# A change to a kernel

A Trainium2 kernel in raw Bass. Each change is traced through the code before it is run; then its result is given, and at the end why.

## The inputs

From the reference program:

~~~python
D_MODEL = 1024
BATCH = 1
SEQ = 512
DEPTH = 1
N_MEM = 256
D_MIX = D_MODEL
D_MLSTM = D_MIX // 2
N_MLSTM_HEADS = 4
MLSTM_HEAD_DIM = D_MLSTM // N_MLSTM_HEADS
MLSTM_CHUNK = 128
CONV_WIDTH = 5
D_GMLP = D_MIX - D_MLSTM
N_GMLP_GROUPS = 4
GMLP_GROUP_DIM = D_GMLP // N_GMLP_GROUPS
GMLP_CHUNK = 128
N_GATES = 4 * N_MLSTM_HEADS
PROJ_COLS = 4 * D_MLSTM + N_GATES + 2 * D_GMLP
N_XATTN_HEADS = 4
XATTN_HEAD_DIM = D_MODEL // N_XATTN_HEADS
N_EXPERT_GROUPS = 4
EXPERTS_PER_GROUP = 8
N_EXPERTS = N_EXPERT_GROUPS * EXPERTS_PER_GROUP
TOP_K_IN_GROUP = 2
D_EXPERT = D_MODEL // 2
MOE_BLOCK = 128
RMS_EPS = 1e-6
LN_EPS = 1e-5
NEG_INIT = -1e30
DEPTH_2 = 2
N_BRANCH = 4
BRANCH_WIDTH = 256
HEAD_DIM = 64
N_HEADS = BRANCH_WIDTH // HEAD_DIM
MLA_Q_RANK = 256
MLA_KV_RANK = 128
MLA_NOPE_DIM = 64
MLA_ROPE_DIM = 32
MLA_V_DIM = BRANCH_WIDTH // N_HEADS
ROPE_BASE = 10000.0
CONV_CH = BRANCH_WIDTH
CONV_WIDTH_2 = 31
FORGET_BIAS_INIT = 3.0
Q_BLOCK = 128
N_GROUPS = 4
TOP_K = 2
def setup_inputs(seed=0):
    out = dict(first_inputs(seed))
    for name, value in second_inputs(seed + 1).items():
        if name != "x":
            out[name + "_2"] = value
    return out
def setup_inputs(seed=0):
    import zlib
    import numpy as np
    out = dict(_drawn_inputs(seed))
    spreads = {}
    factors = {'conv_b': 4.621,
     'ln_v_b': 3.822,
     'b_rg': 3.634,
     'b_re': 4.284,
     'b_gate_2': 8.0,
     'b_forget_2': 64.0,
     'mla_q_norm_2': 8.0,
     'mla_kv_norm_2': 8.0,
     'conv_b_2': 5.443,
     'conv_ln_g_2': 8.0,
     'conv_ln_b_2': 7.07,
     'b_router_group_2': 6.294,
     'b_router_expert_2': 5.291}
    for name, (base, spread) in spreads.items():
        noise = np.random.default_rng([zlib.crc32(name.encode()), seed]).standard_normal(out[name].shape)
        drawn = base * np.exp(spread * noise) if base else spread * noise
        out[name] = jnp.asarray(drawn.astype(out[name].dtype))
    for name, factor in factors.items():
        out[name] = (out[name] * factor).astype(out[name].dtype)
    return out
~~~

## The kernel

This version passes the check below. Parts that the changes do not touch are left out, as marked.

~~~python
from contextlib import ExitStack
import numpy as np
import concourse.bass as bass
from concourse import mybir
from concourse.alu_op_type import AluOpType as ALU
P = 128
F32 = mybir.dt.float32
F32R = mybir.dt.float32r
HI, LO = 0, 1
I32 = mybir.dt.int32
U32 = mybir.dt.uint32
ACT = mybir.ActivationFunctionType
AX_X = mybir.AxisListType.X
BIG = 1e30
D = 1024
S = 512
DC = D // P
TT = S // P
NE = 32
NG = 4
EPG = NE // NG
SLOTS = 64
# ... lines 23 to 30 left out
    def sb(self, name, shape, dtype=F32, side=None):
        return self.stack.enter_context(self.nc.sbuf_tensor(f"{self.name}_{name}", shape, dtype, side=side))
    def sem(self, name):
        handle = self.nc.alloc_semaphore(f"{self.name}_{name}")
        self.sems.append(handle)
        return handle
# ... lines 37 to 44 left out
        self.engine, self.semaphore, self.count = engine, semaphore, 0
# ... lines 46 to 49 left out
def cols(ap, n):
    return ap.unsqueeze(len(ap.shape)).to_broadcast(list(ap.shape) + [n])
class Item:
    def __init__(self, chunk, operands, rows, n, engine, out):
        self.chunk, self.operands, self.rows, self.n, self.engine, self.out = chunk, operands, rows, n, engine, out
WIDTH = 256
FIRST = 4
def dense(nc, name, k, chunks, items, raw_ring=3, side=None, before=None, act_side=None, pe_side=None, banks=8,
          act_item=None, sp_side=None):
    ps = k["ps"]
# ... lines 60 to 62 left out
    nth, counts = [], {"act": 0, "dve": 0}
# ... lines 64 to 178 left out
def by_token(chunk, hT, t, a, b, engine, out, kc=DC):
    return Item(chunk, lambda w: [(hT[:, p, c, t * P:(t + 1) * P], w[:, q, c, a:b]) for c in range(kc) for p, q in PARTS],
                P, b - a, engine, out)
def by_feature(chunk, hT, a, engine, out, n=S, kc=DC):
    return Item(chunk, lambda w: [(w[:, p, c, a:a + P], hT[:, q, c, 0:n]) for c in range(kc) for p, q in PARTS],
                P, n, engine, out)
class TurnSplit:
    def __init__(self, nc, k, tiles, src, dst, n, factor=None, bias=None, spare=None):
        self.nc, self.k, self.tiles, self.src, self.dst, self.n, self.factor = nc, k, tiles, src, dst, n, factor
        self.bias, self.spare = bias, spare
# ... lines 189 to 193 left out
        return self.k["ps"][:, c, 0:self.tiles * P]
# ... lines 195 to 197 left out
                last = self.nc.tensor.transpose(self.bank(c)[:, t * P:(t + 1) * P], self.src(t, c), self.k["ident"][:])
            last.then_inc(self.full, 1)
    def high(self, act, c):
        act.wait_ge(self.full, c + 1)
        scale = 1.0 if self.factor is None else self.factor[:, c:c + 1]
        high = self.dst[:, HI, c, :]
        if self.bias is None:
            self.nc.scalar.activation(high, self.bank(c), ACT.Identity, scale=scale).then_inc(self.high_ready, 1)
# ... lines 206 to 210 left out
        bias = self.bias[:, c:c + 1]
        self.nc.scalar.activation(high, self.bank(c), ACT.Identity, scale=scale, bias=bias).then_inc(self.high_ready, 1)
        act.wait_ge(self.high_ready, c + 1)
        self.nc.scalar.activation(self.spare[:, c, :], high, ACT.Identity, scale=-1.0, bias=bias).then_inc(self.away_ready, 1)
    def low(self, dve, c):
        vec = self.nc.vector
# ... lines 217 to 236 left out
class Split:
# ... lines 238 to 243 left out
    def high(self, act, c):
        self.nc.scalar.activation(self.dst[:, HI, c, :], self.src[:, c, :], ACT.Identity,
                                  scale=self.factor).then_inc(self.high_ready, 1)
# ... lines 247 to 250 left out
def turn_split(nc, name, k, tiles, src, dst, n, factor=None):
    turned = TurnSplit(nc, k, tiles, src, dst, n, factor)
# ... lines 253 to 266 left out
def plain(nc, out, gain=None):
# ... lines 268 to 274 left out
def rms_rows(nc, name, parts, eps, loads=()):
    with Stage(nc, name) as st:
# ... lines 277 to 280 left out
        with nc.Block() as block:
# ... lines 282 to 288 left out
            def _(act):
# ... lines 290 to 293 left out
                act.sem_inc(squared, 1)
# ... lines 295 to 315 left out
        self.column, self.mask, self.row, self.shift, self.add = column, mask, row, shift, add
# ... lines 317 to 323 left out
def attention(nc, name, k, kind, units, query, key, value, out, dv, scale, branches=None):
    ps, ident, vec, sca = k["ps"], k["ident"], nc.vector, nc.scalar
    U = len(units)
    late = 1 if kind in ("stick", "mlstm") else 0
    with Stage(nc, name) as st:
# ... lines 329 to 342 left out
        t_full = st.sem("turned")
# ... lines 344 to 360 left out
        with nc.Block() as block:
# ... lines 362 to 400 left out
            def _(act):
# ... lines 402 to 404 left out
                for n in range(steps):
# ... lines 406 to 408 left out
                    if n < U:
# ... lines 410 to 412 left out
                        if kind in ("softmax", "decayed"):
                            wait(act, t_full, n - 1)
                            src = buf(lg, n) if u.mask is not None else scores(n)
                            sca.activation(buf(pr, n), src, ACT.Exp, bias=nm[:, n:n + 1],
                                           scale=scale if kind == "softmax" else 1.0,
# ... lines 418 to 422 left out
                        else:
# ... lines 424 to 426 left out
                            sca.activation(buf(tmp, n), buf(tmp, n), ACT.Ln, bias=1.0).then_inc(mid, 1)
# ... lines 428 to 433 left out
                    if kind != "stick" and 0 <= m < U:
# ... lines 435 to 437 left out
                        sca.activation(prT[:, m % 2, 0:w_], ps[:, 2 + m % 2, 0:w_], ACT.Identity).then_inc(wt_ready, 1)
# ... lines 439 to 544 left out
    vec, sca = nc.vector, nc.scalar
# ... lines 546 to 599 left out
class ExpertRing:
    def __init__(self, nc, st, w_gate_up, w_down, ff, early):
        self.st, self.w_gate_up, self.w_down, self.ff = st, w_gate_up, w_down, ff
# ... lines 603 to 605 left out
        order = [(s, m) for s in range(self.n) for m in range(2)]
        self.early, self.late = order[:early], order[early:]
    def place(self, parts):
        for s, m in parts:
            if m == 0:
                self.gu[s] = self.st.sb(f"gate_up{s}", [P, 2, DC, self.ff], side="right")
            else:
                self.wd[s] = self.st.sb(f"down{s}", [P, self.ff // P, D], side="right")
# ... lines 614 to 623 left out
    def back(self, j):
        per = 2 * DC * self.ff // (TT * D)
        flat = self.gu[j // per][:].rearrange("p m c f -> p (m c f)")
        a = j % per * TT * D
        return flat[:, a:a + TT * D].rearrange("p (t d) -> p t d", t=TT)
class Router:
# ... lines 630 to 635 stand in the diff
        self.gidxf = st.sb("gidxf", [P, TT, 1])
        self.emax = st.sb("emax", [P, TT, 8])
        self.eidxf = st.sb("eidxf", [P, TT, 2])
        self.hot = st.sb("hot", [P, 2, TT, NE])
        self.both = st.sb("both", [P, TT, NE])
# ... lines 641 to 647 stand in the diff
    TURNS, TAIL = NE // RING, NE % RING
    HALF = FF // 2
    HF = HALF // P
    ident, ps = k["ident"], k["ps"]
    y_dram = nc.dram_tensor(f"{name}_dram_y", [4 * S, D // 2], F32).ap()
    spare_dram = nc.dram_tensor(f"{name}_dram_spare", [4, SLOTS], F32).ap()
    with Stage(nc, name) as st:
        y = st.sb("y", [P, 2, D // 2])
        at_pos = y[:, 0].rearrange("p (j t s) -> p j t s", j=2, t=TT)
        xT = st.sb("xT", [P, DC, SLOTS])
        at_blk = xT[:].rearrange("p c s -> p (c s)")[:, 0:2 * TT * TABLE].rearrange("p (j t b) -> p j t b", j=2, t=TT)
        arena = st.sb("arena", [P, 2, D])
        landing, gathered = arena[0:SLOTS], arena[SLOTS:P, 0]
        if finish is not None:
            finish_rows = st.sb("finish_rows", [P, 2, D])
            finish_landed = st.sem("finish_landed")
        hot, both, gpad, gmax, emax = router.hot, router.both, router.gpad, router.gmax, router.emax
        silu = st.sb("silu", [P, 2, HALF])
        hid = st.sb("hid", [P, 2, HALF])
        hidT = st.sb("hidT", [P, NF, SLOTS])
# ... lines 668 to 671 left out
        nblk = st.sb("nblk", [P, 3, NE])
        ends = st.sb("ends", [P, 3, NE])
        slot = st.sb("slot", [P, TT, NE])
        picked = st.sb("picked", [P, 2, TT, NE])
# ... lines 676 to 679 left out
        table = st.sb("table", [1, 2, NE], I32)
        pair_table = st.sb("pair_table", [1, 1], I32)
        part = st.sb("part", [P, 4, TABLE])
        tokcol = st.sb("tokcol", [SLOTS, TABLE], U32)
        choicecol = st.sb("choicecol", [P, TABLE], U32)
        choicecur = [st.sb(f"choicecur{n}", [P, 1], U32) for n in range(2)]
        tokcur = [st.sb(f"tokcur{n}", [SLOTS, 1], U32) for n in range(2)]
# ... lines 687 to 690 left out
        table_ready = st.sem("table_ready")
        hot_slots_ready = st.sem("hot_slots_ready")
        tokT_ready = st.sem("tokT_ready")
        tokcol_ready = st.sem("tokcol_ready")
# ... lines 695 to 700 stand in the diff
        turned = st.sem("turned")
        xT_scaled = st.sem("xT_scaled")
        xT_ready = st.sem("xT_ready")
# ... lines 704 to 716 left out
        if norm.out is not None:
            norm_rows = ring.gu[2][:].rearrange("p m c f -> p (m c f)")[:, 0:2 * D].rearrange("p (n d) -> p n d", n=2)
            norm_rows_landed, finished, out_stored = (st.sem(n) for n in ("norm_rows_landed", "finished", "out_stored"))
        ps_turn = ps[:, 0, :]
        ps_gu = [ps[:, 1 + q, 0:HALF] for q in range(2)]
        ps_hid = [ps[:, 3 + q, 0:HF * SLOTS] for q in range(2)]
        ps_y = ps[:, 5, :]
        ps_tok = ps[:, 6, 0:TABLE]
        def blocks_of(eng, e):
            return eng.value_load(table[0:1, 0, bass.ds(e, 1)], min_val=1, max_val=S // SLOTS)
        def pairs_of_blocks(eng):
            return eng.value_load(pair_table[0:1, 0:1], min_val=1, max_val=MAX_BLOCKS // 2)
        with nc.Block() as block:
            @block.sync
            def _(sp):
                if finish is not None:
                    for n in range(2):
                        sp.dma_start(finish_rows[:, n], finish[n].partition_broadcast(P)).then_inc(finish_landed, 16)
                ring.load_first(sp, ring.late)
                sp.wait_ge(table_ready, 2)
# ... lines 737 to 751 left out
                for t in range(TT):
                    for j in range(2):
                        a = 2 * S * j + 2 * P * t
                        sp.dma_start(ring.back(j)[:, t, :], y_dram[a:a + 2 * P].rearrange("(p h) d -> p (h d)", p=P)
                                     ).then_inc(back_landed[j * TT + t], 16)
                    if norm.out is not None and t == 0:
                        for n in range(2):
                            sp.dma_start(norm_rows[:, n], norm.rows[n].partition_broadcast(P)).then_inc(norm_rows_landed, 16)
                if norm.out is not None:
                    for t in range(TT):
                        sp.wait_ge(finished, t + 1)
                        sp.dma_start(norm.out[t * P:(t + 1) * P], x[:, t, :]).then_inc(out_stored, 16)
                    sp.wait_ge(out_stored, 16 * TT)
            @block.tensor
            def _(pe):
                pe.wait_ge(hot_slots_ready, 1)
                for j in range(2):
                    for t in range(TT):
                        for q in range(2):
# ... lines 771 to 777 stand in the diff
                    for c in range(1, DC):
                        last = nc.tensor.transpose(ps_turn[:, c * SLOTS:(c + 1) * SLOTS], gathered[:, c * P:(c + 1) * P],
                                                   here)
                    last.then_inc(turned, 1)
                def turn_hid(g, q):
                    pe.wait_ge(hid_ready, g * 2 + (q + 1))
                    for f in range(HF):
                        last = nc.tensor.matmul(ps_hid[q][:, f * SLOTS:(f + 1) * SLOTS],
# ... lines 786 to 793 stand in the diff
                    pe.wait_ge(ring.landed[s][0], (turn_ + 1) * 16)
                    with pe.Fori(0, blocks_of(pe, turn_ * RING + s)):
                        g = pe.snap(done)
                        pe.wait_ge(xT_ready, g + 1)
                        for q in range(2):
                            span = slice(q * HALF, (q + 1) * HALF)
                            for c in range(DC):
                                nc.tensor.matmul(ps_gu[q][0:SLOTS], xT[:, c, :], ring.gu[s][:, 0, c, span],
                                                 start=c == 0, stop=c == DC - 1)
                                last = nc.tensor.matmul(ps_gu[q][SLOTS:P], xT[:, c, :], ring.gu[s][:, 1, c, span],
# ... lines 804 to 806 left out
                        pe.wait_ge(rows_staged, g + 2)
                        turn()
                        turn_hid(g, 1)
                        pe.wait_ge(ring.landed[s][1], (turn_ + 1) * 16)
                        pe.wait_ge(y_copied, g + 1)
                        for f in range(NF):
                            if f % HF == 0:
                                pe.wait_ge(hidT_ready, g * 2 + (f // HF + 1))
                            for h in range(2):
                                last = nc.tensor.matmul(ps_y[h * SLOTS:(h + 1) * SLOTS], hidT[:, f, :],
                                                        ring.wd[s][:, f, h * 512:(h + 1) * 512],
# ... lines 818 to 821 left out
                    for s in range(RING):
                        expert(turn_, s)
                for s in range(TAIL):
# ... lines 825 to 830 stand in the diff
                done = act.alloc_register(f"{name}_done")
                act.reg_mov(done, 0)
                with act.Fori(0, NE) as e:
                    with act.Fori(0, blocks_of(act, e)):
                        g = act.snap(done)
                        for q in range(2):
                            act.wait_ge(gu_ready, g * 2 + (q + 1))
                            nc.scalar.activation(silu[SLOTS:P, q], ps_gu[q][0:SLOTS], ACT.Silu).then_inc(silu_ready, 1)
# ... lines 839 to 844 left out
                sca.activation(added[:, 5, 0:1], k["ones"][:, 0:1], ACT.Sqrt)
                junk = ring.back(1)
                def square(t):
                    act.wait_ge(centred, t + 1)
                    sca.activation(junk[:, t, :], x[:, t, :], ACT.Square,
                                   bias=added[:, 1, t:t + 1] if norm.centre else 0.0,
                                   accum_out=added[:, 2, t:t + 1]).then_inc(squared, 1)
                def rescale(t):
                    act.wait_ge(factors_ready, t + 1)
                    if norm.centre:
                        sca.activation(x[:, t, :], x[:, t, :], ACT.Identity, scale=added[:, 4, t:t + 1],
                                       bias=added[:, 5, t:t + 1]).then_inc(normed, 1)
                    else:
                        sca.activation(x[:, t, :], x[:, t, :], ACT.Identity, scale=added[:, 4, t:t + 1]).then_inc(normed, 1)
# ... lines 859 to 866 left out
            def _(dve):
                link = Chain(dve, chain)
                vec = nc.vector
                def rounded(out, src, scale, shift, least=0.0):
                    link(vec.tensor_scalar(out[0], src, scale, shift, ALU.mult, ALU.add))
                    link(vec.tensor_scalar(out[1], out[0], ROUND, None, ALU.add))
                    link(vec.tensor_scalar(out[2], out[1], -ROUND, least, ALU.add, ALU.max))
                    return out[2]
                dve.sem_inc(y_copied, 1)
                vec.tensor_tensor(diff[:, 0:TT * NG].rearrange("p (t g) -> p t g", t=TT), gpad[:, :, 0:NG],
# ... lines 877 to 883 stand in the diff
                link(vec.tensor_tensor(slot[:], ps[:, 7, 0:TT * NE].rearrange("p (t e) -> p t e", e=NE),
                                       ends[:, 2:3].to_broadcast([P, TT, NE]), ALU.add))
                for j in range(2):
                    link(vec.tensor_tensor(picked[:, j], slot[:], hot[:, j], ALU.mult))
                link(vec.tensor_reduce(slotf[:], picked[:].rearrange("p j t e -> p (j t) e"), AX_X, ALU.add))
                in_block = rounded([blk[:, n] for n in range(3)], slotf[:], 1.0 / SLOTS, 0.5 / SLOTS - 0.5)
                link(vec.scalar_tensor_tensor(pos[:], in_block, -float(SLOTS), slotf[:], ALU.mult, ALU.add))
                vec.tensor_tensor(at_pos.rearrange("p j t s -> p (j t) s"),
                                  k["iota"][:, 0:SLOTS].unsqueeze(1).to_broadcast([P, 2 * TT, SLOTS]),
                                  pos[:].unsqueeze(2).to_broadcast([P, 2 * TT, SLOTS]), ALU.is_equal)
                flat = at_blk.rearrange("p j t b -> p (j t) b")
                link(vec.tensor_tensor(flat, k["iota"][:, 0:TABLE].unsqueeze(1).to_broadcast([P, 2 * TT, TABLE]),
# ... lines 896 to 901 stand in the diff
                vec.tensor_copy(pair_table[:], n_pairs).then_inc(table_ready, 1)
                dve.wait_ge(tokT_ready, 1)
                vec.tensor_scalar(part[:, 0], ps_tok, 1.0, float(4 * S + 2), ALU.is_lt, ALU.mult)
                link(vec.tensor_scalar(part[:, 1], ps_tok, float(S), float(-S), ALU.is_gt, ALU.mult))
                link(vec.scalar_tensor_tensor(part[:, 3], ps_tok, -1.0, part[:, 1], ALU.add, ALU.add))
                vec.tensor_tensor(tokcol[:], part[0:SLOTS, 3], part[0:SLOTS, 0], ALU.add).then_inc(tokcol_ready, 1)
# ... lines 908 to 910 left out
                link(vec.tensor_reduce(gsum[:], expd[:, 0:TT * NG].rearrange("p (t g) -> p t g", t=TT), AX_X, ALU.add))
                link(vec.scalar_tensor_tensor(gsum[:], expd[:, TT * NG:], 1.0, gsum[:], ALU.add, ALU.mult))
# ... lines 913 to 922 stand in the diff
                    first = vec.tensor_tensor(xT[:], view, cols(gain, SLOTS), ALU.mult)
                    if bias is None:
                        first.then_inc(xT_ready, 1)
                    else:
# ... lines 927 to 935 stand in the diff
                dve.reg_mov(done, 0)
                with dve.Fori(0, NE) as e:
                    with dve.Fori(0, blocks_of(dve, e)):
                        g = dve.snap(done)
                        for q in range(2):
                            dve.wait_ge(silu_ready, g * 2 + (q + 1))
                            vec.tensor_tensor(hid[SLOTS:P, q], silu[SLOTS:P, q], ps_gu[q][SLOTS:P], ALU.mult).then_inc(hid_ready, 1)
# ... lines 943 to 948 left out
                        dve.wait_ge(rows_gathered[0], (g + 4) // 2 * 16)
                        dve.wait_ge(rows_gathered[1], (g + 3) // 2 * 16)
                        vec.tensor_scalar(gathered[:], landing[:, bass.ds(g % 2, 1)].rearrange("p one d -> p (one d)"),
                                          1.0, None, ALU.mult).then_inc(rows_staged, 1)
# ... lines 953 to 957 left out
                dve.sem_inc(y_copied, 1)
                def add(t, j):
# ... lines 960 to 962 left out
                    form = (x[:, t, :], ring.back(j)[:, t, :], weight[:, j, t:t + 1], x[:, t, :], ALU.mult, ALU.add)
                    if not j:
                        vec.scalar_tensor_tensor(*form).then_inc(back_used, 1)
                    elif norm.centre:
                        link(vec.scalar_tensor_tensor(*form, accum_out=added[:, 0, t:t + 1]))
                        vec.tensor_scalar(added[:, 1, t:t + 1], added[:, 0, t:t + 1], -1.0 / D, None, ALU.mult).then_inc(centred, 1)
                    else:
                        vec.scalar_tensor_tensor(*form).then_inc(centred, 1)
                def mean(t):
                    dve.wait_ge(squared, t + 1)
                    vec.tensor_scalar(added[:, 3, t:t + 1], added[:, 2, t:t + 1], 1.0 / D, norm.eps, ALU.mult, ALU.add
                                      ).then_inc(mean_ready, 1)
                def factors(t):
                    at = slice(t, t + 1)
                    dve.wait_ge(root_ready, t + 1)
                    if norm.centre:
# ... lines 979 to 982 left out
                def last_factors(t):
                    if norm.out is not None:
                        dve.wait_ge(normed, t + 1)
                        if t == 0:
                            dve.wait_ge(norm_rows_landed, 32)
# ... lines 988 to 993 stand in the diff
                add(0, 0)
                add(0, 1)
# ... lines 996 to 1006 left out
            def _(pool):
                def step_aside():
                    nc.gpsimd.tensor_tensor(aside[:], ident[0:1, 0:1], ident[0:1, 0:1], ALU.mult)
                def gather(n, p):
                    nc.gpsimd.tensor_copy(tokcur[p][:], tokcol[:, bass.ds(n, 1)]).then_inc(tokcur_ready, 1)
                    pool.wait_ge(tokcur_ready, n + 1)
                    step_aside()
                    nc.gpsimd.indirect_dma_start(landing[:, p], None, rows_dram, bass.IndirectOffsetOnAxis(tokcur[p][:], 0),
                                                 bounds_check=S - 1, oob_is_err=False).then_inc(rows_gathered[p], 16)
                def store(n, p):
                    nc.gpsimd.tensor_copy(choicecur[p][:], choicecol[:, bass.ds(n, 1)]).then_inc(choicecur_ready, 1)
                    pool.wait_ge(choicecur_ready, n + 1)
# ... lines 1019 to 1034 stand in the diff
                    for p in range(2):
                        n = pair * 2 + p
                        pool.wait_ge(rows_staged, n + 2)
                        gather(n + 3, 1 - p)
                        pool.wait_ge(y_copied, n + 2)
                        store(n, p)
                for n in range(2):
                    pool.wait_ge(rows_gathered[n], n_pairs * 16 + 32 - 16 * n)
# ... lines 1043 to 1052 left out
COLS = Columns([("g_mix", 8), ("g_xattn", 8), ("g_mem", 8), ("g_moe", 8), ("conv_w", 40), ("conv_b", 8), ("b_s", 4)]
               + [("g_final", 8), ("ln2_g0", 8), ("ln2_b0", 8)]
               + [(f"{n}{l}", w) for l in range(2) for n, w in (("b_gate", 32), ("q_norm", 2), ("kv_norm", 1), ("conv_w2", 62),
                                                               ("conv_b2", 2), ("ln_g2", 2), ("ln_b2", 2),
                                                               ("ln1_g", 8), ("ln1_b", 8))])
ROWS_ = Columns([("gate_b", 16), ("g_head", 512), ("ln_v_g", 512), ("ln_v_b", 512), ("g_final", 1024), ("inv_freq", 16)]
                + [(f"{n}{l}", w) for l in range(2) for n, w in (("b_forget", 4), ("ln1_g", 1024), ("ln1_b", 1024),
                                                                ("ln2_g", 1024), ("ln2_b", 1024))])
def running_log_sigmoid(nc, name, k, f, nf, after_from, b):
    ps = k["ps"]
    with Stage(nc, name) as st:
# ... lines 1064 to 1070 left out
        with nc.Block() as block:
            @block.scalar
            def _(act):
# ... lines 1074 to 1077 left out
                nc.scalar.activation(l1[:], e[:], ACT.Ln, bias=1.0).then_inc(ln_ready, 1)
# ... lines 1079 to 1091 left out
                    last = nc.tensor.matmul(forward[:, u:TT], k["ones"][:], ls[:, 0:TT - u, 0:after_from],
                                            start=False, stop=u == TT - 1)
                if after_from < nf:
                    nc.tensor.matmul(backward, k["after"][:], ls[:, :, after_from:nf], start=True, stop=False)
                    for u in range(1, TT):
                        last = nc.tensor.matmul(backward[:, 0:TT - u], k["ones"][:], ls[:, u:TT, after_from:nf],
                                                start=False, stop=u == TT - 1)
                last.then_inc(summed, 1)
def spread_rows(nc, name, k, r, n, rows):
    ps = k["ps"]
# ... lines 1102 to 1122 left out
def mixer_one(nc, k, x, col, i):
    ps, vec, sca = k["ps"], nc.vector, nc.scalar
    H, DH = 4, P
    with Stage(nc, "mix") as sx:
# ... lines 1127 to 1131 left out
        with Stage(nc, "mixa") as sa:
# ... lines 1133 to 1257 left out
            def by_act(act, c):
# ... lines 1259 to 1263 left out
                if c == 7:
# ... lines 1265 to 1269 left out
                    sca.activation(l1[:], e_[:], ACT.Ln, bias=1.0).then_inc(ln_ready, 1)
# ... lines 1271 to 1278 left out
                        nc.tensor.matmul(forward[:, u:TT], k["ones"][:], ls[:, 0:TT - u, 0:4], start=False, stop=u == TT - 1)
                    nc.tensor.matmul(backward, k["after"][:], ls[:, :, 4:8], start=True, stop=False)
                    for u in range(1, TT):
                        last = nc.tensor.matmul(backward[:, 0:TT - u], k["ones"][:], ls[:, u:TT, 4:8], start=False,
                                                stop=u == TT - 1)
# ... lines 1284 to 1319 left out
            with Stage(nc, "mixg") as st:
# ... lines 1321 to 1324 left out
                with nc.Block() as block:
                    @block.scalar
                    def _(act):
# ... lines 1328 to 1331 left out
                        for t in range(TT):
# ... lines 1333 to 1336 left out
                            act.sem_inc(squared, 1)
# ... lines 1338 to 1358 left out
def project_onto(nc, name, k, hT, w, x, alpha, before):
    chunks = [chunk_of(w, a, a + WIDTH) for a in range(0, D, WIDTH)]
    items = []
    for c in range(D // WIDTH):
        for t in range(TT):
            xs = x[:, t, c * WIDTH:(c + 1) * WIDTH]
            items.append(by_token(c, hT, t, 0, WIDTH, "dve", lambda eng, src, xs=xs: eng.scalar_tensor_tensor(
                xs, xs, alpha, src, ALU.mult, ALU.add)))
    dense(nc, name, k, chunks, items, before=before)
def project_route(nc, name, k, hT, w_dram, x, alpha, before, router, ring, eps, rows, turned_rows, gain, bias=None,
                  store=None, raw_ring=3, residual=None, first=None):
    ps, vec, sca = k["ps"], nc.vector, nc.scalar
    chunks = [chunk_of(w_dram, a, a + WIDTH) for a in range(0, D, WIDTH)]
# ... lines 1372 to 1374 left out
    with Stage(nc, name) as st:
        raw = st.sb("raw", [P, RAW, DC, WIDTH])
        w = st.sb("w", [P, 2, 2, DC, WIDTH], F32R)
# ... lines 1378 to 1384 stand in the diff
        first_high_ready, first_low_ready = st.sem("first_high_ready"), st.sem("first_low_ready")
        (router_landed, high_ready, low_ready, bank_full, summed, chain, mean_ready, root_ready, factors_ready, normed,
         turned, out_by_act, out_by_dve, routed, logits_read, hot_ready, ranked) = (st.sem(n) for n in (
             "router_landed", "high_ready", "low_ready", "bank_full", "summed", "dve_chain", "mean_ready", "root_ready",
             "factors_ready", "normed", "turned", "out_by_act", "out_by_dve", "routed", "logits_read", "hot_ready", "ranked"))
# ... lines 1390 to 1393 left out
        def wait_low(engine, c):
            if c == 0:
                engine.wait_ge(first_low_ready, FIRST)
# ... lines 1397 to 1403 stand in the diff
            def _(sp):
                def load(c):
                    sp.dma_start(raw_of(c), chunks[c]).then_inc(landed[(c - skip) % RAW], 16)
                for c in range(skip, RAW + skip):
                    load(c)
                for dst, src in router.loads:
# ... lines 1410 to 1417 left out
                ring.load_first(sp, ring.early)
# ... lines 1419 to 1424 left out
            def _(pe):
# ... lines 1426 to 1441 left out
                def turn_rows(t):
# ... lines 1443 to 1446 left out
                    for c in range(DC):
                        last = nc.tensor.transpose(ps[:, 2 * (t % 2) + c // 4, c % 4 * P:(c % 4 + 1) * P],
                                                   rows(t)[:, c * P:(c + 1) * P], k["ident"][:])
                    last.then_inc(turned, 1)
                def route(t):
                    if t == 0:
                        pe.wait_ge(router_landed, 16 * len(router.loads))
# ... lines 1454 to 1457 left out
                    for c in range(DC):
                        last = nc.tensor.matmul(logits(t), turned_rows[:, t % 2, c, :], router.w[:, c, :],
                                                start=c == 0, stop=c == DC - 1)
# ... lines 1461 to 1472 stand in the diff
                        project(c, t)
                for t in range(TT - 1):
# ... lines 1475 to 1484 left out
            def _(act):
# ... lines 1486 to 1495 left out
                def norm(t):
# ... lines 1497 to 1499 left out
                    if bias is None and t >= 2:
                        act.wait_ge(turned, t - 1)
                        act.wait_ge(stored[t % 2], 16)
                    if bias is None:
                        sca.activation(rows(t), x[:, t, :], ACT.Identity, scale=r[:, 2, t:t + 1]).then_inc(normed, 1)
                    else:
                        sca.activation(rows(t), x[:, t, :], ACT.Identity, scale=r[:, 2, t:t + 1],
                                       bias=r[:, 3, t:t + 1]).then_inc(normed, 1)
                def out(t):
                    act.wait_ge(turned, t + 1)
                    if t >= 2:
                        act.wait_ge(routed, t - 1)
                    for c in range(DC // 2):
# ... lines 1513 to 1515 left out
                        else:
                            last = sca.activation(turned_rows[:, t % 2, c, :], src, ACT.Identity, scale=gain[:, c:c + 1],
                                                  bias=bias[:, c:c + 1])
# ... lines 1519 to 1532 left out
            def _(dve):
# ... lines 1534 to 1542 left out
                def add(c, t):
# ... lines 1544 to 1551 left out
                    vec.scalar_tensor_tensor(xs, xs, alpha, ps[:, i % 8, 0:WIDTH], ALU.mult, ALU.add).then_inc(summed, 1)
# ... lines 1553 to 1569 left out
                def out(t):
                    dve.wait_ge(turned, t + 1)
# ... lines 1572 to 1581 left out
                def choose(t):
# ... lines 1583 to 1588 left out
                    dve.sem_inc(logits_read, 1)
# ... lines 1590 to 1600 left out
                    vec.tensor_tensor(both[:, t], router.hot[:, 0, t], router.hot[:, 1, t], ALU.add).then_inc(hot_ready, 1)
# ... lines 1602 to 1670 left out
        vec, k, ang = self.nc.vector, self.k, self.ang
# ... lines 1672 to 1676 left out
        link = Chain(dve, self.chain)
# ... lines 1678 to 1692 left out
def token_mixer(nc, name, k, x, col, i, l, router, ring, rows_dram, norm):
    ps, vec, sca = k["ps"], nc.vector, nc.scalar
    alpha = (2.0 * 2) ** 0.25
    H = 4
    with Stage(nc, name) as sx:
# ... lines 1698 to 1702 left out
        with Stage(nc, name + "a") as sa:
# ... lines 1704 to 1711 left out
            with Stage(nc, name + "v") as sc:
# ... lines 1713 to 1850 left out
                silu = cg
# ... lines 1852 to 1888 left out
                def by_act(act, n, emptied):
# ... lines 1890 to 1895 left out
                    if n == 11:
                        act.sem_inc(squared, 1)
# ... lines 1898 to 1900 left out
                    if n == 16:
                        act.wait_ge(za_turned, 1)
                        for c in range(3):
                            gain = col(f"q_norm{l}")[:, c:c + 1] if c < 2 else col(f"kv_norm{l}")
# ... lines 1905 to 1919 left out
                    if n == 26:
                        for c in range(2):
                            act.wait_ge(ys_turned, c + 1)
                            sca.activation(silu[:, c, :], mla_bank(c), ACT.Silu, scale=col(f"ln_g2{l}")[:, c:c + 1],
                                           bias=col(f"ln_b2{l}")[:, c:c + 1]).then_inc(silu_ready, 1)
                        act.wait_ge(silu_ready, 2)
                        sca.copy(yT[:, HI], silu[:]).then_inc(high_ready, 1)
# ... lines 1927 to 1948 left out
                                    last = nc.tensor.transpose(ps[0:96, j, t * P:(t + 1) * P], src[:, t, j % H, :], k["ident"][:])
# ... lines 1950 to 1992 left out
class GatedBranches:
# ... lines 1994 to 2017 left out
    def load(self, sp, u):
# ... lines 2019 to 2022 left out
        sp.dma_start(self.raw[:, slot, 0:DC], self.w_gates[:, :, b * D + a:b * D + a + P]).then_inc(self.landed[slot], 16)
# ... lines 2024 to 2031 left out
        ps, nc = self.k["ps"], self.nc
# ... lines 2033 to 2068 left out
    def act_steps(self, act, pieces):
        until = (pieces + 1) // 3
        for u in range(self.next["act"], until):
# ... lines 2072 to 2076 left out
            if u in self.by_log:
# ... lines 2078 to 2082 left out
                sca.activation(sg, sg, ACT.Exp, scale=-1.0).then_inc(self.gate_ready, 1)
            else:
                sca.activation(sg, z, ACT.Tanh, scale=0.5, bias=self.half_b[:, g:g + 1]).then_inc(self.gate_ready, 1)
# ... lines 2086 to 2088 left out
        vec = self.nc.vector
        def link(instruction):
            self.chained += 1
            instruction.then_inc(self.dve_chain, 1)
            dve.wait_ge(self.dve_chain, self.chained)
# ... lines 2094 to 2109 left out
    def finish(self, next_raw, next_dram, next_landed):
# ... lines 2111 to 2129 left out
def program(nc, i, out, dump=None):
    with ExitStack() as ctx:
        ps = ctx.enter_context(nc.psum_tensor("ps", [P, 8, 512], F32))
        with Stage(nc, "all") as st:
# ... lines 2134 to 2142 left out
            col = lambda n: columns[:, COLS.at[n][0]:COLS.at[n][1]]
# ... lines 2144 to 2151 left out
            with Stage(nc, "m1") as s1:
                w_sT = s1.sb("w_sT", [P, 4, P])
                k["mask_ge"] = s1.sb("mask_ge", [P, 2 * S - P])
                k["after"] = s1.sb("after", [P, P])
# ... lines 2156 to 2160 left out
                k["start_up"] = lambda h: start_up(nc, k, x, i["x"][0], h, columns, i["columns"], loads, col)
                k["w_sT"], k["ln_v"] = w_sT, ln_v
                k["rows"]["g_head"] = g_head[:]
                mixer_one(nc, k, x, col, i)
            dump and dump("mix", x)
            with Stage(nc, "m3") as s3:
                router = Router(s3, i["w_rg"][0], i["b_rg"][0], i["w_re"][0], i["b_re"][0])
                rows_dram = nc.dram_tensor("e0_dram_rows", [S, D], F32).ap()
                ring = ExpertRing(nc, s3, i["w_gate_up"][0], i["w_down"][0], 512, 3)
                cross_attention(nc, k, x, col, i, router, ring, rows_dram)
# ... lines 2171 to 2177 stand in the diff
                    router = Router(sr, i["w_router_group_2"][l], i["b_router_group_2"][l], i["w_router_expert_2"][l],
                                    i["b_router_expert_2"][l])
                    rows_dram = nc.dram_tensor(f"e{l + 1}_dram_rows", [S, D], F32).ap()
                    ring = ExpertRing(nc, sr, i["w_exp_gate_up_2"][l], i["w_exp_down_2"][l], 256, 5)
                    token_mixer(nc, f"t{l}", k, x, col, i, l, router, ring, rows_dram, norm)
                    dump and dump(f"tm{l}", x)
# ... lines 2184 to 2190 stand in the diff
    def cols_(v):
        return v.reshape(-1, P).T
    parts = {"g_mix": cols_(inputs["g_mix"]), "g_xattn": cols_(inputs["g_xattn"]), "g_mem": cols_(inputs["g_mem"]),
             "g_moe": cols_(inputs["g_moe"]), "conv_w": cols_(inputs["conv_w"]), "conv_b": cols_(inputs["conv_b"]),
             "b_s": inputs["b_s"][0].T, "g_final": cols_(inputs["g_final"]), "ln2_g0": cols_(inputs["ln2_g_2"][0]),
             "ln2_b0": cols_(inputs["ln2_b_2"][0])}
    for l in range(2):
        for n, src in (("b_gate", "b_gate_2"), ("q_norm", "mla_q_norm_2"), ("kv_norm", "mla_kv_norm_2"),
                       ("conv_w2", "conv_w_2"), ("conv_b2", "conv_b_2"), ("ln_g2", "conv_ln_g_2"), ("ln_b2", "conv_ln_b_2"),
                       ("ln1_g", "ln1_g_2"), ("ln1_b", "ln1_b_2")):
            parts[f"{n}{l}"] = cols_(inputs[src][l])
    return np.ascontiguousarray(np.concatenate([parts[n] for n in COLS.at], axis=1))
def rows_of(inputs):
# ... lines 2204 to 2206 left out
    for l in range(2):
        for n, src in (("b_forget", "b_forget_2"), ("ln1_g", "ln1_g_2"), ("ln1_b", "ln1_b_2"), ("ln2_g", "ln2_g_2"),
# ... lines 2209 to 2241 left out
~~~

## The check

Each version is built for the chip and then run in the instruction-level simulator with its race detector on. The run must end, and the outputs must be finite and agree with the reference within bounds. A version can fail by a data race, a semaphore race, a deadlock, NaN or inf, wrong values, a read of memory that it has not written, or a refusal by the build. The simulator fills memory that was never written with NaN and refuses most reads of bytes that still belong to an earlier tile.

## Change 1, to the kernel above

~~~diff
--- before.py
+++ after.py
@@ -630,6 +630,7 @@
     def __init__(self, st, w_rg, b_rg, w_re, b_re):
         self.w = st.sb("router", [P, DC, NG + NE])
         self.bias = st.sb("router_bias", [P, NG + NE])
+        self.r = st.sb("r", [P, 5, TT])
         self.gpad = st.sb("gpad", [P, TT, 8])
         self.gmax = st.sb("gmax", [P, TT, 8])
         self.gidx = st.sb("gidx", [P, TT, 8], U32)
@@ -641,7 +642,7 @@
         self.loads = [(self.w[:, :, 0:NG], w_rg.rearrange("(c p) n -> p c n", p=P)),
                       (self.w[:, :, NG:], w_re.rearrange("(c p) n -> p c n", p=P)),
                       (self.bias[:, 0:NG], b_rg.partition_broadcast(P)), (self.bias[:, NG:], b_re.partition_broadcast(P))]
-def moe(nc, name, k, x, rows_dram, gain, bias, ring, router, norm, alpha=1.0, finish=None):
+def moe(nc, name, k, x, rows_dram, scaled, gain, bias, ring, router, norm, alpha=1.0, finish=None):
     FF = ring.ff
     NF = FF // P
     RING = ring.n
@@ -695,6 +696,10 @@
         choicecol_ready = st.sem("choicecol_ready")
         tokcur_ready = st.sem("tokcur_ready")
         choicecur_ready = st.sem("choicecur_ready")
+        near = st.sb("near", [P, 2 * TT])
+        near_pos = y[:, 1].rearrange("p (n s) -> p n s", s=SLOTS)
+        first_pos = silu[:].rearrange("p q f -> p (q f)")[:, 0:TT * SLOTS].rearrange("p (t s) -> p t s", t=TT)
+        first_pos_ready = st.sem("first_pos_ready")
         rows_gathered = [st.sem(f"rows_gathered{n}") for n in range(2)]
         landing_cleared = st.sem("landing_cleared")
         rows_staged = st.sem("rows_staged")
@@ -771,7 +776,6 @@
                             last = nc.tensor.matmul(ps_tok[q * SLOTS:(q + 1) * SLOTS], at_pos[:, j, t, :], at_blk[:, j, t, :],
                                                     start=j + t == 0, stop=j + t == TT)
                 last.then_inc(tokT_ready, 1)
-                pe.wait_ge(table_ready, 2)
                 def turn():
                     here = ident[SLOTS:P, SLOTS:P]
                     nc.tensor.matmul(ps_turn[:, 0:SLOTS], gathered[:, 0:P], here, start=True, stop=True)
@@ -786,8 +790,15 @@
                                                 hid[SLOTS:P, q, f * P:(f + 1) * P], ident[SLOTS:P, SLOTS:P],
                                                 start=True, stop=True)
                     last.then_inc(hid_turned, 1)
-                pe.wait_ge(rows_staged, 1)
-                turn()
+                def first_rows():
+                    pe.wait_ge(first_pos_ready, 1)
+                    for c in range(DC):
+                        for t in range(TT):
+                            last = nc.tensor.matmul(ps_turn[:, c * SLOTS:(c + 1) * SLOTS], x[:, t, c * P:(c + 1) * P],
+                                                    first_pos[:, t, :], start=t == 0, stop=t == TT - 1)
+                    last.then_inc(turned, 1)
+                first_rows()
+                pe.wait_ge(table_ready, 2)
                 done = pe.alloc_register(f"{name}_done")
                 pe.reg_mov(done, 0)
                 def expert(turn_, s):
@@ -825,6 +836,8 @@
                     expert(TURNS, s)
             @block.scalar
             def _(act):
+                nc.scalar.activation(landing[:].rearrange("p n d -> p (n d)"), k["ones"][0:SLOTS, 0:1].to_broadcast([SLOTS, 2 * D]),
+                                     ACT.Identity, scale=0.0).then_inc(landing_cleared, 1)
                 act.wait_ge(diff_ready, 1)
                 nc.scalar.activation(expd[:], diff[:], ACT.Exp).then_inc(exp_ready, 1)
                 act.wait_ge(table_ready, 2)
@@ -877,7 +890,7 @@
                                   gmax[:, :, 0:1].to_broadcast([P, TT, NG]), ALU.subtract)
                 link(vec.tensor_tensor(diff[:, TT * NG:], emax[:, :, 1], emax[:, :, 0], ALU.subtract))
                 vec.tensor_copy(gpad[:, 0, 0:1], diff[:, 0:1]).then_inc(diff_ready, 1)
-                blocks = rounded([nblk[:, n] for n in range(3)], ps[:, 6, 0:NE], 1.0 / SLOTS, 0.5 - 0.5 / SLOTS, 1.0)
+                blocks = rounded([nblk[:, n] for n in range(3)], ps[:, 7, TT * NE:(TT + 1) * NE], 1.0 / SLOTS, 0.5 - 0.5 / SLOTS, 1.0)
                 link(vec.tensor_tensor_scan(ends[:, 0], blocks, blocks, 0.0, ALU.add, ALU.bypass))
                 link(vec.tensor_tensor(ends[:, 1], ends[:, 0], blocks, ALU.subtract))
                 link(vec.tensor_scalar(ends[:, 2], ends[:, 1], float(SLOTS), None, ALU.mult))
@@ -896,6 +909,13 @@
                                        in_block.unsqueeze(2).to_broadcast([P, 2 * TT, TABLE]), ALU.is_equal))
                 vec.tensor_tensor(flat, flat, k["choice"][:].rearrange("p j t -> p (j t)").unsqueeze(2).to_broadcast(
                     [P, 2 * TT, TABLE]), ALU.mult).then_inc(hot_slots_ready, 1)
+                link(vec.tensor_scalar(near[:], in_block, 0.0, None, ALU.is_equal))
+                if not scaled:
+                    for j in range(2):
+                        last = vec.tensor_tensor(near[:, j * TT:(j + 1) * TT], near[:, j * TT:(j + 1) * TT], router.r[:, 2], ALU.mult)
+                    link(last)
+                link(vec.tensor_tensor(near_pos, at_pos.rearrange("p j t s -> p (j t) s"), cols(near[:], SLOTS), ALU.mult))
+                vec.tensor_tensor(first_pos, near_pos[:, 0:TT], near_pos[:, TT:], ALU.add).then_inc(first_pos_ready, 1)
                 vec.tensor_copy(table[0:1, 0], blocks[0:1]).then_inc(table_ready, 1)
                 vec.tensor_copy(table[0:1, 1], ends[0:1, 0])
                 n_pairs = rounded([pairs[:, n] for n in range(3)], ends[0:1, 0, NE - 1:NE], 0.5, 0.25)
@@ -913,10 +933,8 @@
                 link(vec.reciprocal(weight[:, 0], gsum[:]))
                 link(vec.tensor_tensor(weight[:, 1], weight[:, 0], expd[:, TT * NG:], ALU.mult))
                 if alpha != 1.0:
-                    dve.wait_ge(finish_landed, 32)
-                    for t in range(TT):
-                        last = vec.scalar_tensor_tensor(x[:, t, :], x[:, t, :], alpha, finish_rows[:, 0], ALU.mult, ALU.mult)
-                    link(last)
+                    def grow(t):
+                        return vec.scalar_tensor_tensor(x[:, t, :], x[:, t, :], alpha, finish_rows[:, 0], ALU.mult, ALU.mult)
                 def turn_copy(n):
                     dve.wait_ge(turned, n)
                     view = ps_turn.rearrange("p (c s) -> p c s", c=DC)
@@ -927,9 +945,13 @@
                         first.then_inc(xT_scaled, 1)
                         dve.wait_ge(xT_scaled, n)
                         vec.tensor_tensor(xT[:], xT[:], cols(bias, SLOTS), ALU.add).then_inc(xT_ready, 1)
-                dve.wait_ge(rows_gathered[0], 16)
-                vec.tensor_copy(gathered[:], landing[:, 0]).then_inc(rows_staged, 1)
+                dve.sem_inc(rows_staged, 1)
                 turn_copy(1)
+                if finish is not None:
+                    dve.wait_ge(finish_landed, 32)
+                    for t in range(2):
+                        last = grow(t)
+                    link(last)
                 dve.wait_ge(rows_gathered[1], 16)
                 vec.tensor_copy(gathered[:], landing[:, 1]).then_inc(rows_staged, 1)
                 done = dve.alloc_register(f"{name}_done")
@@ -988,6 +1010,9 @@
                         link(vec.tensor_tensor(x[:, t, :], x[:, t, :], norm_rows[:, 0], ALU.mult))
                         vec.tensor_tensor(x[:, t, :], x[:, t, :], norm_rows[:, 1], ALU.add).then_inc(finished, 1)
                 if finish is not None:
+                    for t in range(2, TT):
+                        last = grow(t)
+                    link(last)
                     for t in range(TT):
                         last = vec.scalar_tensor_tensor(x[:, t, :], finish_rows[:, 1], alpha, x[:, t, :], ALU.mult, ALU.add)
                     link(last)
@@ -1019,16 +1044,15 @@
                     step_aside()
                     nc.gpsimd.indirect_dma_start(y_dram, bass.IndirectOffsetOnAxis(choicecur[p][:], 0), y[:, p], None,
                                                  bounds_check=4 * S - 1, oob_is_err=False).then_inc(y_stored[p], 16)
-                nc.gpsimd.memset(landing[:], 0.0).then_inc(landing_cleared, 1)
                 pool.wait_ge(landing_cleared, 1)
                 pool.wait_ge(tokcol_ready, 1)
-                for n in range(2):
-                    gather(n, n)
+                pool.sem_inc(tokcur_ready, 1)
+                gather(1, 1)
+                gather(2, 0)
+                nc.gpsimd.dma_start(spare_dram[0:1], ident[0:1, 0:SLOTS]).then_inc(rows_gathered[0], 16)
                 for n in range(4):
                     nc.gpsimd.dma_start(spare_dram[n:n + 1], ident[0:1, 0:SLOTS]).then_inc(y_stored[n % 2], 16)
                 pool.wait_ge(choicecol_ready, 1)
-                pool.wait_ge(rows_staged, 1)
-                gather(2, 0)
                 pool.wait_ge(table_ready, 2)
                 n_pairs = pairs_of_blocks(pool)
                 with pool.Fori(0, n_pairs) as pair:
@@ -1378,7 +1402,7 @@
         ring.place(ring.early)
         stats = st.sb("stats", [P, TT, n_chunks, vec.BN_STATS_DIM])
         mv = st.sb("mv", [P, TT, vec.BN_AGGR_DIM])
-        r = st.sb("r", [P, 5, TT])
+        r = router.r
         landed = [st.sem(f"weights_landed{n}") for n in range(RAW)]
         skip = 0 if first is None else 1
         raw_of = lambda c: raw[:, (c - skip) % RAW] if c >= skip else first[0]
@@ -1397,7 +1421,7 @@
             else:
                 engine.wait_ge(low_ready, c)
         logits = lambda t: ps[:, 4 + t % 2, 0:NG + NE]
-        counts, rank = ps[:, 6, 0:NE], ps[:, 7, 0:TT * NE].rearrange("p (t e) -> p t e", e=NE)
+        rank = ps[:, 7, 0:(TT + 1) * NE].rearrange("p (t e) -> p t e", e=NE)
         both = router.both
         with nc.Block() as block:
             @block.sync
@@ -1461,12 +1485,9 @@
                     last.then_inc(routed, 1)
                 def count(t):
                     pe.wait_ge(hot_ready, t + 1)
-                    nc.tensor.matmul(counts, k["ones"][:], both[:, t, :], start=t == 0, stop=t == TT - 1)
-                    last = nc.tensor.matmul(rank[:, t, :], k["before"][:], both[:, t, :], start=t == 0, stop=t == TT - 1)
-                    if t + 1 < TT:
-                        last = nc.tensor.matmul(rank[:, t + 1:TT, :], k["ones"][:],
-                                                both[:, t:t + 1, :].to_broadcast([P, TT - 1 - t, NE]), start=False, stop=False)
-                    last.then_inc(ranked, 1)
+                    nc.tensor.matmul(rank[:, t, :], k["before"][:], both[:, t, :], start=t == 0, stop=False)
+                    nc.tensor.matmul(rank[:, t + 1:TT + 1, :], k["ones"][:], both[:, t:t + 1, :].to_broadcast([P, TT - t, NE]),
+                                     start=False, stop=t == TT - 1).then_inc(ranked, 1)
                 before.pe(pe)
                 for c in range(n_chunks - 1):
                     for t in range(TT):
@@ -2171,7 +2192,7 @@
                 dump and dump("xa", x)
                 ring.place(ring.late)
                 norm = Norm(False, 1e-6, (col("g_final"),), (gain_row("g_final"),))
-                moe(nc, "e0", k, x, rows_dram, col("g_moe"), None, ring, router, norm)
+                moe(nc, "e0", k, x, rows_dram, False, col("g_moe"), None, ring, router, norm)
             dump and dump("first", x)
             for l in range(2):
                 with Stage(nc, f"r{l}") as sr:
@@ -2184,7 +2205,7 @@
                     ring.place(ring.late)
                     norm = Norm(True, 1e-5, () if l else (col("ln2_g0"), col("ln2_b0")),
                                 (gain_row(f"ln2_g{l}"), gain_row(f"ln2_b{l}")), out[0] if l else None)
-                    moe(nc, f"e{l + 1}", k, x, rows_dram, col(f"ln1_g{l}"), col(f"ln1_b{l}"), ring, router, norm,
+                    moe(nc, f"e{l + 1}", k, x, rows_dram, True, col(f"ln1_g{l}"), col(f"ln1_b{l}"), ring, router, norm,
                         (2.0 * 2) ** 0.25, (gain_row(f"ln1_g{l}"), gain_row(f"ln1_b{l}")))
                 dump and dump(f"ln{l}2", x)
 def columns_of(inputs):
~~~

### Trace

1. The hunks in order.
 - Router gains `self.r` [P,5,TT]; `moe` gains `scaled`.
 - New `near`, views `near_pos` (in `y[:,1]`) and `first_pos` (in `silu`), and semaphore `first_pos_ready`.
 - PE: `pe.wait_ge(table_ready, 2)` moves after a new `first_rows()`, which replaces the wait on `rows_staged` and `turn()`.
 - ACT: clears `landing` with an activation.
 - DVE: block counts come from bank 7, columns 128 to 159; `near` and `first_pos` are computed; the `alpha` growth of `x` becomes `grow`, two tiles early and two late; the first staging becomes `sem_inc(rows_staged, 1)`.
 - Pool: memset and `gather(0,0)` go; `sem_inc(tokcur_ready, 1)`, `gather(1,1)`, `gather(2,0)` and a dummy DMA on `rows_gathered[0]` come.
 - `project_route`: `r = router.r`, `counts` dropped, `rank` five groups wide. Callers pass `scaled`.

2. View sizes. `y` is [P,2,512]. `at_pos` fills `y[:,0]` with 2*4*64 = 512 words; `near_pos` fills `y[:,1]` as 8 x 64. `silu` is [P,2,HALF]: with FF 512, HALF 256, 512 words, and `first_pos` needs 4*64 = 256. With FF 256, HALF 128, 256 words, exactly enough. Shapes fit in both layers. `near` adds 32 bytes and `r` moves stage.

3. Rank matmuls. For t=0, `before` writes group 0 with start, clearing the bank 7 bits in all quadrants; then `ones` writes groups 1..4 with start=False onto clear bits, so they overwrite. t=1: group 1 accumulates, groups 2..4 accumulate. t=3: `before` onto group 3, `ones` onto `rank[:,4:5]`, with broadcast [P,1,32]. Group 4 collects all four tiles, the total count that `counts` held. Columns 128..159 match `ps[:, 7, TT*NE:(TT+1)*NE]`. `ranked` rises once per t, as before. Does anything else use bank 7? `logits` uses banks 4 and 5, `turn_rows` 0 to 3; `add` uses `i % 8`, including bank 7, a use already present for `rank`. The new columns lie in the same bank, so they inherit its waits.

4. `near`. `in_block` is `rounded(...)` out[2], the block index, [P,8] ordered (j t), as `slotf` is. The shape handed to the sum `[P, 2*TT]` matches. Block 0 in the global numbering is expert 0's first block, since `blocks` has least 1. `near` is 1 for assignments in block 0. For a token, the two choices are different experts, so at most one of the two is in block 0. `near_pos` = `at_pos * near`; the sum over j gives `first_pos[token, t, s]`. The matmul over t of `x[:,t,c]`.T by `first_pos` yields [feature, slot], which is what transposing gathered rows gives: x^T of the slot's token. Empty slots give zero, as the cleared landing did.

5. Do the rows equal `x` at that time? For `scaled` False, `rows(t)` = `x * r[:,2]`, from `sca.activation(rows(t), x[:, t, :], ... scale=r[:, 2, t:t + 1])`, and `near` is multiplied by `router.r[:, 2]`, [P,TT], for each j. The MoE leaves `x` unnormalised there, so agreement holds. For True, the layer norm has bias: `rows` = `x*r2 + r3`. Is `rows(t)` a separate buffer or `x`? With bias, the residual wants the normalised value: `grow` does `x * alpha * finish_rows[0]` and then adds `finish_rows[1]*alpha`, that is alpha*(x*g + b), so x must already be the normalised row. Thus `x` is scaled and no factor is needed. The consistency of `finish` with `x` settles this.

6. `gain` enters after: `turn_copy(1)` multiplies `ps_turn` by gain and adds the bias. Empty slots give the bias in either form. `turned` first value 1 from `first_rows`, matching `dve.wait_ge(turned, n)` with n=1.

7. `x` read against written. PE reads all of `x` in `first_rows`; the former `grow` loop ran before the turn. Now the two early `grow`s follow `turn_copy(1)`, which waits `turned` >= 1, raised by the last matmul; matmuls complete in order, so all reads are over. The late `grow(2..3)` stands in the `finish` block after the loops, followed by `link(last)`; `link` waits only on its chain. Does one `link(last)` cover t=2 as well? DVE completes in queue order by the strict FIFO the Trainium skill states, and the `for t ... link(last)` form relies on a later op's increment. `finish_rows[:, 1]` was loaded by the wait of 32. Where does this block stand relative to `add(0,0)`? It is printed before `add(0, 0)`, in the same `if finish is not None` block, with `for t in range(TT)` following. The first two tiles are grown once and the last two once. Good.

8. `alpha != 1.0` versus `finish`: `grow` is defined only when alpha is not 1; both callers with `finish` pass (4)**0.25 = 1.414. No NameError.

9. `near_pos` in `y[:,1]`: who else writes `y[:,1]`? Output blocks odd, written long after by the y copies. Whichever engine does it, the y copy needs PE's ps_y, which follows `first_rows`, which follows `first_pos_ready`. `at_pos` in `y[:,0]` is likewise read by PE and DVE before. `first_pos` in `silu`: ACT writes `silu` after `gu_ready`, after PE passes `xT_ready`, after `turned`. Ordered.

10. RAW on DVE: `at_pos` was written by an unlinked `vec.tensor_tensor(at_pos ...)` before; two linked ops follow, so it is complete by in-order completion. `near` linked before use; for `not scaled` the two products write halves, `link(last)`. `near_pos` linked. `first_pos` signals. `at_blk` sits in `xT`: `turn_copy(1)` writes `xT`, and PE's reads of `at_blk` precede `first_rows` in queue order. Closed.

11. PE bank use: `ps_turn` is bank 0, `ps[:,0,:]`. `first_rows` writes start=t==0 on column range c: 64 columns, each group closed before the next start, so clearing the bank's bits harms no open group. M is 128, x slice stationary [128,128], moving [128,64], output [128,64]. Legal. Did DVE read bank 0 before? No new conflict; `ps_tok` is bank 6, block counts bank 7, earlier also waited through stage ends. PE does not write bank 7 in `moe`.

12. `table_ready` ordering: 2 is raised by DVE after `first_pos_ready`, and the PE's `first_rows` needs no later DVE. DVE then waits `tokT_ready`, raised before `first_rows`. No cycle.

13. Landing clear by ACT: `landing = arena[0:SLOTS]`, [64,2,1024]; input `k["ones"]` [64,1] broadcast to [64,2048]; scale 0.0 gives 0. `landing_cleared` 1; Pool waits for it. `gathered` is `arena[SLOTS:P,0]`, disjoint partitions. ACT is at the start of its block, no wait. Immediate scale; the bias takes its default, as elsewhere. Does `Identity` cost a table matter? Only time.

14. Pool counts. `tokcur_ready` is sem_inc'd to 1; `gather(1,1)`: tensor_copy then_inc gives 2, wait `n+1` = 2. Could `sem_inc` and the copy race? The copy alone could give 1, the wait needs both, so it means both complete. `gather(2,0)`: waits 3. In loop, pair 0: `gather(3,1)`, waits 4. Agrees.

15. `rows_gathered[0]`: formerly gather 0 gave 16, gather 2 gave 32. Now `gather(2,0)` and the dummy each give 16, two DMAs in flight on one semaphore. DVE's in-loop wait at g=0: `(0+4)//2*16` = 32, `rows_gathered[1]` `(3)//2*16` = 16. At g=0 the value 32 needs both complete, so data landed. At g=1: [0] (5//2)*16 = 32, [1] 32. The next increment on [0] is `gather(4,0)`, issued in pair 0, p=1, after `rows_staged >= 3`. `rows_staged`: sem_inc 1, landing[1] copy 2, g=0 copy 3. The g=0 copy follows the wait at 32, so no overlap. Nothing waits 16 on [0] now. `landing[:,1]` for block 1: `gather(1,1)`; wait [1] 16; matched.

16. `gather(2,0)` into `landing[:,0]`: nothing reads it for block 0, so no `rows_staged` wait is needed; the clear precedes. But the stale values: for partitions out of bounds, landing keeps zeros (previously block 0's rows), finite. `tokcur[0]` is first written by gather 2; `tokcur[0]` next rewritten by gather 4 after `rows_staged >= 3`, which implies completion.

17. Dummy DMA: `spare_dram[0:1]` is written by the dummy and again by n=0 of the y_stored loop, on the same Pool queue, with no wait between. Both write `ident[0:1,0:64]`.

18. Question: is that write-write pair a race to a detector? The Trainium skill says two DMAs through the same engine are not ordered, so completion of the first before the second is not guaranteed. The dummy raises `rows_gathered[0]`, and Pool waits for it only at the end with `n_pairs*16 + 32`. The loop's n=0 DMA to `spare_dram[0:1]` follows immediately. No wait on `rows_gathered[0]` stands between them, so two writes to the same 256 DRAM bytes are unordered. The bytes are equal, so values survive, but the check's data race rule names DRAM and does not ask whether values differ. The four passing DMAs used separate rows n:n+1, each its own row, consistent with that care.

19. The `sem_inc(rows_staged, 1)` by DVE sequencer: followed by a datapath increment from the copy later; the PE waits g+2 = 2. PE's wait for 2 needs both. `gathered` for turn 1 is written by that copy, with `first_rows` not reading it. Closed.

20. Weighing: the arithmetic, counts and orders of the new path close. One access stays open on every schedule: the dummy DMA and the n=0 DMA both write `spare_dram[0:1]` with nothing between. If same-queue DMAs are treated as ordered by the detector it would pass; the page gives no such order. The forecast is a data race in DRAM, met in the first `moe` call.

Verdict before the run: it fails with a data race (chance of passing: 35 in 100).

### Result

The version failed with a data race.

~~~text
RaceCondition: Single-core race (core 0)
WRITE(e0_dram_spare) without proper synchronization with prior op WRITE(e0_dram_spare) that updates e0_rows_gathered0 to 32, but this WRITE only waited on e0_rows_gathered0 >= 0 since its last clear or decrement (180 increments before that are not counted). Both are SDMA packets (numbered per (queue, engine) ring, over the whole run, in the order their producers registered them): prior is packets on SWDGE queue 0 (qPoolDynamic) engines 0,1,2,3,4,5,6,7,8,9,10,11,12,13,14,15 (#2 on engine 0); current is packets on SWDGE queue 0 (qPoolDynamic) engines 0,1,2,3,4,5,6,7,8,9,10,11,12,13,14,15 (#3 on  [cut]
Prior Instruction I-7137 :  PL DMACopy out=[dt.float32@e0_dram_spare_set:[[4, 16], [1, 1], [1, 4]]] in=[dt.float32@all_ident_set:[[128, 1], [4, 16], [1, 4]]] queue=qPoolDynamic mode=Copy oob_is_err=True cce_op=AluOpType.bypass single_packet=False ant_dge_precooked=False  update:S[e0_rows_gathered0]+=16
Current Instruction I-7138 :  PL DMACopy out=[dt.float32@e0_dram_spare_set:[[4, 16], [1, 1], [1, 4]]] in=[dt.float32@all_ident_set:[[128, 1], [4, 16], [1, 4]]] queue=qPoolDynamic mode=Copy oob_is_err=True cce_op=AluOpType.bypass single_packet=False ant_dge_precooked=False  update:S[e0_y_stored0]+=16
~~~

## Trying a fix

Step 18 found it: I-7137, the dummy that takes `e0_rows_gathered0` to 32, and I-7138, the n=0 write that updates `e0_y_stored0`, both write row 0 of `e0_dram_spare` unordered. A repair must supply separate bytes; a fifth row keeps every count and adds no wait.

~~~diff
--- before.py
+++ after.py
@@ -652,5 +652,5 @@
     ident, ps = k["ident"], k["ps"]
     y_dram = nc.dram_tensor(f"{name}_dram_y", [4 * S, D // 2], F32).ap()
-    spare_dram = nc.dram_tensor(f"{name}_dram_spare", [4, SLOTS], F32).ap()
+    spare_dram = nc.dram_tensor(f"{name}_dram_spare", [5, SLOTS], F32).ap()
     with Stage(nc, name) as st:
         y = st.sb("y", [P, 2, D // 2])
@@ -1050,5 +1050,5 @@
                 gather(1, 1)
                 gather(2, 0)
-                nc.gpsimd.dma_start(spare_dram[0:1], ident[0:1, 0:SLOTS]).then_inc(rows_gathered[0], 16)
+                nc.gpsimd.dma_start(spare_dram[4:5], ident[0:1, 0:SLOTS]).then_inc(rows_gathered[0], 16)
                 for n in range(4):
                     nc.gpsimd.dma_start(spare_dram[n:n + 1], ident[0:1, 0:SLOTS]).then_inc(y_stored[n % 2], 16)
~~~

Rows 0 to 3 go to the `y_stored` writes and row 4 to the dummy, so the five writes share no byte. The counts stay: 32 on `rows_gathered[0]` still needs `gather(2, 0)` and the dummy. The DRAM tensor grows by 256 bytes. What remains is a second fault behind the first, in the new `first_rows` path or the late `grow`; their printed orders close, so a pass is likely. Chance of passing: 85 in 100.

The patched version passed the check.

The run confirms that separate rows remove the reported pair and that no second fault shows in the check; the patched version was not run on a chip. The patch cures the fault: the two writes share no bytes, and no order is added. It gives up 256 bytes of DRAM in each of the three `moe` calls. A `pool.wait_ge(rows_gathered[0], 32)` ahead of the `range(4)` loop would also order the pair, so a repair need not supply separate bytes, as the text before the run said it must.

## Why change 1 failed

The deciding rule is the one in the Trainium skill's page on DMA: two DMAs through one engine and queue are not ordered in their writes, and what orders them is a wait for the first one's full completion count before the second is issued. Equal data is no exemption for the checker. Before the change, the four `y_stored` writes had a row each, and no other printed line wrote `spare_dram`.

On a chip the two writes would also be unordered, but both copy the same `ident[0:1, 0:SLOTS]`, and no printed line reads `spare_dram`, so only the checker objects. Not run on a chip.

The trace in hindsight. Steps 17 and 18 decided it, and both hold on the point that mattered: one destination row, one queue, no wait between. One clause of step 18 is false: the printed check lists a data race but does not name DRAM, although the conclusion drawn there holds.

Step 5 rested partly on lines left out, since the definition of `rows` is not printed. The patched version keeps the rest of the change, so steps 3 to 6 on the counts and the first rows, step 7 on the late `grow`, and steps 14 to 16 on the semaphore values are supported in the simulator. That settles nothing about the chip. Step 20's doubt whether the detector would treat one queue as ordered is settled: for two writes it does not.

To carry over. When a DMA is added, even a filler that only keeps a semaphore count, check its destination bytes against every DMA that may still be in flight, on the same queue or another. Two DMA writes to the same bytes need an order that rests on the completion of the first; neither identical data nor queue order gives it.
